# A change to a kernel

A Trainium2 kernel in raw Bass for eight cores. Each change is traced through the code before it is run; then its result is given, and at the end why.

## The inputs

From the reference program:

~~~python
D_MODEL = 1024
BATCH = 1
SEQ = 512
DEPTH = 1
N_META = 16
N_HEADS = 16
N_KV_HEADS = 4
HEAD_DIM = 64
Q_GROUP = N_HEADS // N_KV_HEADS
WINDOW = 128
BLOCK = 128
SSM_WIDTH = D_MODEL // 2
SSM_GROUP_CH = 16
SSM_GROUPS = SSM_WIDTH // SSM_GROUP_CH
SSM_STATE = 64
N_DIR = 2
DT_MIN = 1e-3
DT_MAX = 1e-1
D_FF = 2816
EPS = 1e-6
NEG = -1e30
ATTN_Q = N_HEADS * HEAD_DIM
ATTN_KV = N_KV_HEADS * HEAD_DIM
SPLITS = [ATTN_Q, ATTN_Q + ATTN_KV, ATTN_Q + 2 * ATTN_KV,
          ATTN_Q + 2 * ATTN_KV + SSM_WIDTH,
          ATTN_Q + 2 * ATTN_KV + SSM_WIDTH + D_MODEL]
IN_COLS = ATTN_Q + 2 * ATTN_KV + SSM_WIDTH + 2 * D_MODEL
kernel_name = "hybrid_s5_swa_macaron_encoder"
~~~

The reference program's inputs, by name, type and shape, before any split over the cores:

~~~text
x: float32 [1, 512, 1024]
meta_tokens: float32 [16, 1024]
ffn1_norm: float32 [1, 1024]
ffn1_w_gate: float32 [1, 1024, 2816]
ffn1_w_up: float32 [1, 1024, 2816]
ffn1_w_down: float32 [1, 2816, 1024]
mix_norm: float32 [1, 1024]
w_in: float32 [1, 1024, 4096]
ssm_lam_re: float32 [1, 2, 32, 64]
ssm_lam_im: float32 [1, 2, 32, 64]
ssm_log_dt: float32 [1, 2, 32]
ssm_b_re: float32 [1, 2, 32, 64, 16]
ssm_b_im: float32 [1, 2, 32, 64, 16]
ssm_c_re: float32 [1, 2, 32, 16, 64]
ssm_c_im: float32 [1, 2, 32, 16, 64]
ssm_d: float32 [1, 512]
ssm_w_glu: float32 [1, 512, 512]
attn_sink: float32 [1, 16]
w_branch_ssm: float32 [1, 512, 1024]
w_branch_attn: float32 [1, 1024, 1024]
w_out: float32 [1, 1024, 1024]
ffn2_norm: float32 [1, 1024]
ffn2_w_gate: float32 [1, 1024, 2816]
ffn2_w_up: float32 [1, 1024, 2816]
ffn2_w_down: float32 [1, 2816, 1024]
final_norm: float32 [1024]
~~~

## The kernel

This version passes the check below. Parts that the changes do not touch are left out, as marked.

~~~python
import math
from contextlib import ExitStack
import numpy as np
import concourse.bass as bass
from concourse import mybir
F32 = mybir.dt.float32
F32R = mybir.dt.float32r
ALU = mybir.AluOpType
ACT = mybir.ActivationFunctionType
AX = mybir.AxisListType
CORES = 8
P = 128
D = 1024
KD = D // P
SEQ, META = 512, 16
T = META + SEQ
OWN = SEQ // CORES
# ... lines 18 to 20 left out
FF = 2816
KF = FF // P
FH = KF // 2
# ... lines 24 to 26 left out
HEADS, KVH, DH, QG = 16, 4, 64, 4
WINDOW = 128
AHEAD = OWN + WINDOW
BLOCKS = (T - WINDOW - AHEAD) // OWN + 1
KEYS = AHEAD + BLOCKS * META + WINDOW
# ... lines 32 to 34 left out
SSM = GROUPS * CH
# ... lines 36 to 38 left out
NCH = T // CHUNK
OCH = OWN // CHUNK
PCH = 72
COL_Q, COL_K, COL_V = 0, HEADS * DH, (HEADS + KVH) * DH
COL_U = (HEADS + 2 * KVH) * DH
COL_GS = COL_U + SSM
COL_GA = COL_GS + D
# ... lines 46 to 50 left out
SLOTS, ADDED, MORE = 4, 3, 6
TILES = HEADS // 2
# ... lines 53 to 61 left out
C_U = 2 * (FH + KD)
C_K = C_U + 2
C_V = C_K + 1
C_Q = C_V + 1
C_GATE = C_Q + 4
C_GLU = C_GATE + 8
C_BA = C_GLU + 1
# ... lines 69 to 86 stand in the diff
    return [(i, c - SSM_AT - SSM_STAGES * i) for i in range(KS) if 0 <= c - SSM_AT - SSM_STAGES * i <= SSM_STAGES]
S_ADDED = SLOTS
S_HI = S_ADDED + ADDED
S_X = S_HI + 2
S_MORE = S_X + 1
S_SCAN = S_MORE + 2
S_KEYS = S_MORE + MORE + 1
N_SLOTS = S_KEYS + 1
OPENED = {S_HI: C_K, S_HI + 1: C_V, S_X: C_V, S_KEYS: C_GLU,
          **{n: C_U - 4 for n in range(S_ADDED, S_HI)}, **{n: C_Q + 7 for n in range(S_MORE, S_SCAN)},
          **{n: C_Q + 9 for n in range(S_SCAN, S_KEYS)}}
def slots():
    slot, before, last = [], [], {}
# ... lines 100 to 104 left out
        before.append(last.get(n, OPENED[n] if n in (S_HI, S_HI + 1, S_X) else None))
        last[n] = free[n] = c
    return slot, before
SLOT, BEFORE = slots()
# ... lines 109 to 121 left out
def after(eng, sem, n):
    if n > 0:
        eng.wait_ge(sem, n)
def build(nc, tokens, key_distance, ssm_mask, ffn1_norm, ffn1_w_gate, ffn1_w_up, ffn1_w_down, mix_norm, w_in,
# ... lines 126 to 128 left out
    with ExitStack() as ctx:
        def sb(name, shape, dt=F32, stack=ctx):
            return stack.enter_context(nc.sbuf_tensor(name, shape, dt))
        def sem(name):
            return ctx.enter_context(nc.semaphore(name))
        with ExitStack() as s0:
            xh = sb("xh", [P, KD, T], F32R, s0)
            xl = sb("xl", [P, KD, T], F32R, s0)
# ... lines 137 to 151 left out
        xn = dist_area[:, 0:KD * OWN].rearrange("p (k n) -> p k n", k=KD)
        sc = over_x(3, KEYS)
        y_row = over_x(2, 4 * P)
        pt = y_row[:, :, 0:KEYS].rearrange("p t (j n) -> p t j n", n=P)
# ... lines 156 to 164 left out
        ident = sb("ident", [P, P])
# ... lines 166 to 190 left out
        PS = ctx.enter_context(nc.psum_tensor("PS", [P, 8, 512], F32))
# ... lines 192 to 230 left out
            kT = sb("kT", [P, 2, T], stack=s2)
# ... lines 232 to 240 left out
        xo = sums[:, 0:KD * OWN].rearrange("p (k n) -> p k n", k=KD)
# ... lines 242 to 245 left out
        with ExitStack() as s2:
# ... lines 247 to 251 left out
            mg = sb("mg", [P, 2, 2, KD // 2, OWN], stack=s2)
            sqo = sb("sqo", [P, KD, OWN], stack=s2)
            yas = sb("yas", [P, KD, OWN], stack=s2)
            f1 = sb("f1", [P, 2, 4 * OWN], stack=s2)
# ... lines 256 to 259 left out
            more = sb("more", [P, MORE - 1, CW], stack=s2)
            ggs = sb("ggs", [P, KF, OWN], stack=s2)
# ... lines 262 to 274 left out
        w_hi, w_lo, chunk_done = sem("w_hi"), sem("w_lo"), sem("chunk_done")
        half_loaded = sem("half_loaded")
        x_tr, x_copied = sem("x_tr"), sem("x_copied")
        norms = [{k: sem(f"{k}_{n}") for k in ("sq_ready", "xh_ready", "sum_ready", "xl_ready", "ssq_mm", "var_ready",
# ... lines 279 to 285 left out
        u_mm, u_ready, k_mm, k_ready, v_ready = (sem(n) for n in ("u_mm", "u_ready", "k_mm", "k_ready", "v_ready"))
# ... lines 287 to 294 left out
        ev_ready, tr_mm, gates_ev, gates_sig = sem("ev_ready"), sem("tr_mm"), sem("gates_ev"), sem("gates_sig")
        (s_mm, biased, negm_ready, exp_done, p_ready, t_mm, pt_act, xk_ready, rk_mm, rk_ready, pv_mm, yas_ready, dist_in) = (
            sem(n) for n in ("s_mm", "biased", "negm_ready", "exp_done", "p_ready", "t_mm", "pt_act", "xk_ready", "rk_mm", "rk_ready",
                             "pv_mm", "yas_ready", "dist_in"))
        glu_sig, ysf_ready, mg_ready = (sem(n) for n in ("glu_sig", "ysf_ready", "mg_ready"))
        own = [{k: sem(f"own_{k}_{n}") for k in ("sq_ready", "ssq_mm", "var_ready", "rstd_ready", "xn_ready")}
               for n in (2, 3)]
        silu2, gg2 = sem("silu2"), sem("gg2")
# ... lines 303 to 305 left out
        def tile(t):
            return slice(t * P, min((t + 1) * P, T))
        def x_bank(k):
            return k + 1 if k < KD - 1 else 2
        def pair_of(bank):
            return PS[:, bank:bank + 2, 0:HALF]
        def in_halves(row):
            return row.rearrange("p (a n) -> p a n", a=2)
        def ssm_banks(c):
            part = c % (FH + KD)
            if part >= FH:
                return [2, 3, 6, 7]
            first = 4 * (1 - (c // (FH + KD) * FH + part) % 2)
            return [first, first + 1, first + 2, first + 3]
# ... lines 320 to 326 stand in the diff
        def of_keys(row):
            blocks = row[..., AHEAD:KEYS - WINDOW].rearrange("p (b n) -> p b n", n=META)
            return row[..., 0:AHEAD], blocks, row[..., KEYS - WINDOW:KEYS]
        def words(c):
            return FH * P if c < C_U and c % (FH + KD) >= FH else CW
# ... lines 332 to 335 left out
        def raw(c):
            n = SLOT[c]
            if n < S_ADDED:
                return ring[:, n]
            if n < S_HI:
                return added[:, n - S_ADDED] if n < S_HI - 1 else prm_slot
            if n < S_X:
                return wh_slot[:, n - S_HI]
            if n < S_MORE:
                return x_slot[:]
            if n == S_KEYS:
                return keys_slot[:]
            return more_in[:, (n - S_MORE) // 2] if n in (S_MORE, S_SCAN) else more[:, n - S_MORE - (1 if n < S_SCAN else 2)]
# ... lines 349 to 356 left out
        def kview(w):
            return w.rearrange("(k p) n -> p k n", p=P)
        @block.sync
        def _(sp):
            def weight_chunk(c, parts, first_half=None):
                if BEFORE[c] is not None:
                    sp.wait_ge(chunk_done, BEFORE[c] + 1)
                elif S_ADDED <= SLOT[c] < S_HI:
                    all_kept(sp)
                elif S_MORE <= SLOT[c] < S_SCAN:
# ... lines 367 to 372 stand in the diff
                    sp.dma_start(*first_half).then_inc(half_loaded, 16)
                for dst, src in parts:
                    sp.dma_start(dst, src).then_inc(w_loaded[SLOT[c]], LOAD // len(parts))
                if c == DIST_AFTER:
                    for b in (0, 1):
                        for dst, src in zip(of_keys(dist[b * OWN:(b + 1) * OWN, :]), key_pieces(key_distance)):
                            sp.dma_start(dst, src).then_inc(dist_in, 16)
            def cols_of(c, first, n, w, k0, nk, col):
                return (raw(c)[:, first:first + nk * n].rearrange("p (k n) -> p k n", k=nk),
                        kview(w)[:, k0:k0 + nk, col:col + n])
            for half in (0, 1):
                cols = slice(half * D // 2, (half + 1) * D // 2)
                sp.dma_start(x_nat[0:REST, FULL, cols], tokens[FULL * P:T, cols]).then_inc(x_loaded[half], 16)
                sp.dma_start(x_nat[:, 0:FULL, cols], tokens[0:FULL * P, cols].rearrange("(t p) n -> p t n", p=P)
                             ).then_inc(x_loaded[half], 16)
            for half in (0, 1):
                for f in range(half * FH, (half + 1) * FH):
                    c = c_up(f)
                    parts = [cols_of(c, 0, P, ffn1_w_gate[0], 0, KD, f * P),
                             cols_of(c, KD * P, P, ffn1_w_up[0], 0, KD, f * P)]
                    if c == 0:
                        weight_chunk(c, parts[1:], parts[0])
                    else:
                        weight_chunk(c, parts)
                for m in range(KD):
                    c = c_down(half, m)
                    weight_chunk(c, [cols_of(c, 0, P, ffn1_w_down[0], half * FH, 6, m * P),
# ... lines 400 to 439 stand in the diff
                    weight_chunk(c, [cols_of(c, 0, D, ffn2_w_down[0], 2 * j, 2, 0)])
                else:
                    weight_chunk(c, [cols_of(c, D, D, ffn2_w_down[0], 2 * j + 1, 1, 0)],
                                 cols_of(c, 0, D, ffn2_w_down[0], 2 * j, 1, 0))
            for h, part in enumerate(HALVES):
                sp.wait_ge(own[1]["xn_ready"], h + 1)
                sp.dma_start(out.rearrange("k p n -> p k n")[:, part], xn[:, part]).then_inc(stored, 16)
            sp.wait_ge(stored, 32)
        @block.gpsimd
        def _(pool):
# ... lines 450 to 498 left out
            def token_rstd(n):
                pool.wait_ge(norms[n]["var_ready"], 1)
                pool.tensor_tensor(rcol[:, 0:FULL + 1], var[:], expo[:].to_broadcast([P, FULL + 1]), ALU.pow
                                   ).then_inc(norms[n]["rcol_ready"], 1)
# ... lines 503 to 513 left out
            for k in range(KD):
                pool.wait_ge(norms[0]["sq_ready"], k + 1)
# ... lines 516 to 614 left out
            pool.wait_ge(chunk_done, C_U)
# ... lines 616 to 626 left out
            pool.wait_ge(chunk_done, C_V + 1)
# ... lines 628 to 644 left out
        def _(pe):
            def chunk_ready(c):
                if c < C_Q:
                    pe.wait_ge(w_hi, c + 2)
                    pe.wait_ge(w_lo, c + 2)
                else:
# ... lines 651 to 661 stand in the diff
                                            xt[:, k, a * HALF:(a + 1) * HALF],
                                            start=k == 0 and n == 0, stop=k == nk - 1 and n == 2)
# ... lines 664 to 675 stand in the diff
                for j in range(4):
                    o = TR_COL[b] + j * OWN
                    for h in (0, 1):
                        cols = slice((2 * j + h) * OWN, (2 * j + h + 1) * OWN)
                        ins = pe.matmul(PS[half_of(h), TR_BANK[b], o:o + OWN], ev[:, b % 2, cols], fold[:], start=True, stop=True)
                ins.then_inc(tr_mm, 1)
            def sum_squares(n):
                s = norms[n]
                pe.wait_ge(s["sum_ready"], KD + 1)
                for t in range(FULL + 1):
                    cols = tile(t)
# ... lines 687 to 705 left out
            def ssm_kernels(c):
                banks = ssm_banks(c)
# ... lines 708 to 720 left out
            def ssm_lags(c, h):
                banks = ssm_banks(c)
# ... lines 723 to 739 left out
            def up_chunk(f):
# ... lines 741 to 751 left out
                if f == 1:
                    pe.wait_ge(norms[0]["var_ready"], 1)
# ... lines 754 to 773 left out
                def beside(step):
# ... lines 775 to 779 left out
                if f == 1:
                    pe.wait_ge(norms[0]["rstd_ready"], 1)
                stand(4 * b + 2, c, KD, KD, xh, xl, beside=beside).then_inc(chunk_done, 1)
            def down_chunk(half, m):
# ... lines 784 to 791 left out
                def beside(step):
# ... lines 793 to 798 left out
                stand(down_bank(half, m), c, 0, FH, gh, gl, gl_ready if m == 0 else None, half * FH, beside
                      ).then_inc(chunk_done, 1)
# ... lines 801 to 820 left out
            for j in (0, 1):
                c = C_U + j
                chunk_ready(c)
                for t in (0, 1):
                    bt = 2 * j + t
# ... lines 826 to 832 stand in the diff
                    if bt == 1:
                        spread_rstd(1)
                        pe.wait_ge(norms[1]["rstd_ready"], 1)
# ... lines 836 to 842 stand in the diff
                back = slice(T - WINDOW, T)
                of_hi, of_lo = ((xh[:, :, 0:P], xl[:, :, 0:P]), xk, (xh[:, :, back], xl[:, :, back]))[t]
                for k in range(KD):
                    for n, (xt, w) in enumerate(((of_hi, hi(C_V)), (of_hi, left(C_V)), (of_lo, hi(C_V)))):
                        ins = pe.matmul(PS[:, bank, o:o + nv], xt[:, k, :],
# ... lines 848 to 866 stand in the diff
                pe.wait_ge(u_in[i // 2], 16 * CHUNK)
                after(pe, sin_ev, 6 * i)
                for ri, bank in ((0, 6), (1, 0)):
                    for g in range(GB):
                        for part in (F, B):
                            ins = pe.matmul(PS[part, bank + g // 4, (g % 4) * NCH:(g % 4 + 1) * NCH],
                                            w1b[par][:, ri, g, part], U[:, i * GB + g, :], start=True, stop=True)
                    ins.then_inc(sin_mm, 1)
            def ssm_output(i):
                par = i % 2
                pe.wait_ge(toep_in[par], 16 * (i // 2 + 1))
                pe.wait_ge(u_own_ready, 1)
                for h in (0, 1):
                    four = slice(4 * h, 4 * h + 4)
                    q = 2 * par + h
                    pe.matmul(PS[q * 32:(q + 1) * 32, Y_BANK[i // 2], :],
                              u_own[:, i * GB + 4 * h:i * GB + 4 * h + 4, :].rearrange("p g k -> p (g k)"),
                              toep[:, par, four, :].rearrange("p g n -> p (g n)"), start=True, stop=True)
                if i == 0:
                    pe.wait_ge(q_ready, 2)
                pe.wait_ge(c_paired, i + 1)
                pe.wait_ge(ahead_ready, i + 1)
                for m in (0, 1):
                    for n, c in enumerate((0, 0, 1, 2)):
                        for j in range(GB // 2):
                            ins = pe.matmul(PS[2 * CH * j:2 * CH * (j + 1), 4, i * OWN:(i + 1) * OWN],
                                            c_pair[:, c, j, m:m + 2, :].rearrange("p q c -> p (q c)"),
                                            W[:, n, 2 * j + m].rearrange("p t k -> p (t k)"),
                                            start=m == 0 and n == 0, stop=m == 1 and n == 3)
                ins.then_inc(y_mm, 1)
            def turn_y(n):
                pe.wait_ge(y_rows, n + 1)
                for t in range(CHUNK):
                    for h in (0, 1):
                        o = PS[h * OWN:(h + 1) * OWN, 5, n * P:(n + 1) * P].rearrange("p (r t k) -> p r t k", r=2, t=CHUNK)
                        ins = pe.matmul(o[:, :, t, :], y_row[:, n, t * 4 * CH:(t + 1) * 4 * CH], row_pick[:, h::2, :],
                                        start=True, stop=True)
                ins.then_inc(y_turned, 1)
            def scores(t):
                a, b, rp = t // 4, t // 2 % 2, t % 2
                part = slice(b * DH, (b + 1) * DH)
                if t == 0:
                    pe.wait_ge(sin_ev, 6 * KS)
                after(pe, biased, t - 3)
                q = qT[part, a, 2 * rp:2 * rp + 2, :].rearrange("p r n -> p (r n)")
                for dst, keys in zip(of_keys(PS[:, score_bank(t), 0:KEYS]), key_pieces(kT[part, a])):
                    ins = pe.matmul(dst, q, keys, start=True, stop=True)
                ins.then_inc(s_mm, 1)
            def turn_probs(t):
# ... lines 916 to 922 stand in the diff
                if t == 0:
                    pe.wait_ge(y_ev, 2)
                pe.wait_ge(pt_act, t + 1)
                dims = slice((2 * a + b) * DH, (2 * a + b + 1) * DH)
                for j in range(KTILES):
                    for r in (0, 1):
                        own = slice(r * OWN, (r + 1) * OWN)
                        ins = pe.matmul(PS[own, 4, t * OWN:(t + 1) * OWN], vt[:, j, dims], pt[:, t % 2, j, own],
# ... lines 931 to 934 left out
            ssm_input(0)
            chunk_ready(C_V)
            pe.wait_ge(k_ready, 2)
            pe.wait_ge(xk_ready, 1)
            for n, row in enumerate((rk, rstd_b[0:1, T - WINDOW:T])):
                ins = pe.matmul(PS[:, 5, 256 + n:257 + n], row, ones[0:1, 0:1], start=True, stop=True)
            ins.then_inc(rk_mm, 1)
            for t in range(KTILES):
                ins = value_tile(t)
# ... lines 944 to 986 stand in the diff
                    chunk_ready(C_GLU)
                    stream(ACC_BANK[B_GLU], C_GLU, lambda j: z[:, j * OWN:(j + 1) * OWN], KS, True, True
                           ).then_inc(chunk_done, 1)
                turn_probs(t)
            values(TILES - 1)
# ... lines 992 to 1048 stand in the diff
                                 start=j == 0, stop=j == KF // 2 - 1)
            for j in range(KF // 2 - 1):
                pe.wait_ge(gg2, j // 2 + 1)
                chunk_ready(C_DOWN2 + j)
                for n in (0, 1):
                    down_part(j, 0, n)
# ... lines 1055 to 1063 stand in the diff
            chunk_ready(C_END - 1)
            down_part(last, 1, 0).then_inc(down2_half, 1)
            down_part(last, 1, 1).then_inc(chunk_done, 1)
            for n in (0, 1):
                turn(B_DOWN2 + n)
            for h, part in enumerate(HALVES):
                pe.wait_ge(own[1]["sq_ready"], h + 1)
                for k in range(part.start, part.stop):
                    ins = pe.matmul(PS[0:OWN, 5, 0:1], sqo[:, k, :], ones[:, 0:1], start=k == 0, stop=k == KD - 1)
            ins.then_inc(own[1]["ssq_mm"], 1)
            pe.wait_ge(own[1]["rstd_ready"], 1)
# ... lines 1075 to 1077 left out
        def _(act):
            def tn(k):
                return prm[:, k]
            def split_hi(c):
                after(act, chunk_done, c - 1)
                act.wait_ge(w_loaded[SLOT[c]], LOAD * FILLS[c])
                act.activation(hi(c)[:, 0:words(c)], raw(c)[:, 0:words(c)], ACT.Copy).then_inc(w_hi, 1)
            def evacuate(b):
                if b == B_DOWN2:
                    act.wait_ge(down2_half, 1)
                else:
                    act.wait_ge(chunk_done, BLOCK_END[b] + 1)
                after(act, tr_mm, b - 1)
                dst, src = ev[:, b % 2], PS[:, ACC_BANK[b], :]
                if b < B_GATE:
                    dst = dst.rearrange("p (r b d) -> p r b d", b=2, r=QG)
                    src = src.rearrange("p (b r d) -> p r b d", b=2, r=QG)
                act.activation(dst, src, ACT.Copy).then_inc(ev_ready, 1)
            def norm_hi(n, k, ready, count):
                act.wait_ge(ready, count)
                act.activation(xh[:, k, :], hT[:, k, :], ACT.Copy, scale=gains[:, n, k:k + 1]
                               ).then_inc(norms[n]["xh_ready"], 1)
# ... lines 1100 to 1103 left out
            def rstd_out(n):
                act.wait_ge(norms[n]["bcast_mm"], 1)
                act.activation(rstd_b[:, 0:FULL * P], PS[:, 6, :], ACT.Copy)
                act.activation(rstd_b[:, FULL * P:T], PS[:, 7, 0:REST], ACT.Copy).then_inc(norms[n]["rstd_ready"], 1)
            def ssm_kernels(c, stages):
                banks = ssm_banks(c)
                for i, stage in ssm_slots(c):
# ... lines 1111 to 1116 left out
                    if stage == 4:
                        act.wait_ge(w1t_mm, i + 1)
                        after(act, w1_kept, 16 * i)
                        for ri in (0, 1):
                            act.activation(w1[:, ri].rearrange("p (a g) n -> p a (g n)", a=2),
                                           PS[:, banks[2 * ri]:banks[2 * ri] + 2, :], ACT.Copy).then_inc(w1_ev, 1)
                    if stage == 6:
                        act.wait_ge(lag_mm, i + 1)
                        after(act, lag0_ready, i)
                        act.activation(lag0, PS[:, banks[2], 0:P], ACT.Copy).then_inc(lag_ev, 1)
# ... lines 1127 to 1219 left out
            def state_inputs(i):
                after(act, sx_ready, i - 1)
                for ri, bank in ((0, 6), (1, 0)):
                    act.wait_ge(sin_mm, 2 * i + ri + 1)
                    def src(part):
                        return PS[part, bank:bank + 2, 0:4 * NCH].rearrange("p a (g k) -> p a g k", g=4)
                    def dst(part, cols):
                        return sin_[part, i % 2, ri, :, cols].rearrange("p (a g) k -> p a g k", a=2)
                    act.activation(dst(F, slice(0, NCH - OCH)), src(F)[:, :, :, OCH:NCH], ACT.Copy).then_inc(sin_ev, 1)
                    act.activation(dst(F, slice(NCH - OCH, NCH)), src(F)[:, :, :, 0:OCH], ACT.Copy).then_inc(sin_ev, 1)
                    act.activation(dst(B, slice(None, None, -1)), src(B), ACT.Copy).then_inc(sin_ev, 1)
            def queries(a):
                act.wait_ge(tr_mm, a + 1)
                act.activation(qT[:, a].rearrange("p r n -> p (r n)"), PS[:, 4, TR_COL[a]:TR_COL[a] + QG * OWN], ACT.Copy,
                               scale=DH ** -0.5).then_inc(q_ready, 1)
            def gates_out(n):
                act.wait_ge(tr_mm, B_GATE + n + 1)
                act.activation(gsig[:, 4 * n:4 * (n + 1), :].rearrange("p m n -> p (m n)"),
                               PS[:, TR_BANK[B_GATE + n], 0:4 * OWN], ACT.Copy).then_inc(gates_ev, 1)
            def y_out(n):
# ... lines 1240 to 1246 left out
                act.activation(y1[:, n * P:(n + 1) * P], PS[:, 4, n * P:(n + 1) * P], ACT.Copy).then_inc(y_ev, 1)
# ... lines 1248 to 1252 left out
            def values_out():
                act.wait_ge(rk_mm, 1)
                act.wait_ge(chunk_done, C_V + 1)
                act.activation(rcol[:, FULL + 1:FULL + 3], PS[:, 5, 256:258], ACT.Copy).then_inc(rk_ready, 1)
                act.wait_ge(rk_ready, 1)
                for t in range(KTILES):
                    bank, o = value_at(t)
                    ins = act.activation(vt[:, t, :], PS[:, bank, o:o + KVH * DH], ACT.Copy, scale=value_rstd(t))
                ins.then_inc(v_ready, 1)
            state_inputs(0)
# ... lines 1263 to 1292 stand in the diff
                if t == TILES - 1:
                    evacuate(B_GLU)
            act.wait_ge(pv_mm, TILES)
            act.activation(yas[:], PS[:, 4, :].rearrange("p (m n) -> p m n", m=KD), ACT.Copy).then_inc(yas_ready, 1)
            act.wait_ge(tr_mm, B_GLU + 1)
            act.activation(sig[:].rearrange("p b n -> p (b n)"), PS[:, 5, KS * OWN:2 * KS * OWN], ACT.Sigmoid).then_inc(glu_sig, 1)
# ... lines 1299 to 1309 stand in the diff
        def _(ve):
            link = Chain(ve, dve_chain)
            def as_f32(ap):
                return ap.bitcast(F32)
            def tt(o, x0, x1, op):
# ... lines 1315 to 1328 left out
            def norm_start(n):
                ve.memset(ssum, 0.0).then_inc(norms[n]["sum_ready"], 1)
            def norm_step(n, k):
# ... lines 1332 to 1338 left out
                ve.scalar_tensor_tensor(out=xl[:, k, :], in0=hT[:, k, :], scalar=gains[:, n, k:k + 1],
                                        in1=as_f32(xh[:, k, :]), op0=ALU.mult, op1=ALU.subtract
                                        ).then_inc(s["xl_ready"], 1)
# ... lines 1342 to 1384 left out
            def own_lag0(i):
                ve.wait_ge(lag_ev, i + 1)
                after(ve, toep_kept, 16 * CHUNK * i)
                own = tmp[:, 0, 0:P]
# ... lines 1389 to 1582 left out
            for i in range(KS):
                scan(i)
                if i == 0:
                    ve.wait_ge(chunk_done, C_V + 1)
# ... lines 1587 to 1592 left out
            def maxima(t):
                ve.wait_ge(s_mm, t + 1)
# ... lines 1595 to 1603 left out
            def normalised(t):
# ... lines 1605 to 1607 left out
                ve.tensor_scalar(sc[:, t % 3], sc[:, t % 3], den[:, t:t + 1], None, ALU.mult).then_inc(p_ready, 1)
# ... lines 1609 to 1632 left out
            for h in (0, 1):
                ve.wait_ge(tr_mm, B_BS + h + 1)
# ... lines 1635 to 1637 left out
                ve.tensor_tensor(mg[:, h, 0], mg[:, h, 0], mg[:, h, 1], ALU.add).then_inc(mg_ready, 1)
# ... lines 1639 to 1642 left out
            def own_var(n, tokens_in):
                ve.wait_ge(own[n]["ssq_mm"], 1)
                ve.tensor_scalar(var_o[0:tokens_in], PS[0:tokens_in, 5, 0:1], 1.0 / D, EPS, ALU.mult, ALU.add
                                 ).then_inc(own[n]["var_ready"], 1)
            for h, part in enumerate(HALVES):
                ve.wait_ge(tr_mm, B_OUT + h + 1)
                link(ve.tensor_tensor(h_own[:, part], h_own[:, part],
                                      PS[:, 4 + h, 0:4 * OWN].rearrange("p (m n) -> p m n", m=KD // 2), ALU.add))
                own_gained(0, part).then_inc(own[0]["xn_ready"], 1)
# ... lines 1652 to 1664 stand in the diff
                ve.wait_ge(tr_mm, b - 1)
                ve.wait_ge(own[0]["rstd_ready"], 1)
# ... lines 1667 to 1675 stand in the diff
                                             in0=PS[:, 6 + h, 0:4 * OWN].rearrange("p (m n) -> p m n", m=KD // 2),
                                             op0=ALU.mult, op1=ALU.add))
                ve.tensor_tensor(sqo[:, part], h_own[:, part], h_own[:, part], ALU.mult).then_inc(own[1]["sq_ready"], 1)
            for part in HALVES:
                link(own_gained(1, part))
            own_var(1, OWN)
            ve.wait_ge(bcast_o_mm, 1)
            for part in HALVES:
                ve.tensor_tensor(xn[:, part], xn[:, part], PS[:, 4, 0:OWN].unsqueeze(1).to_broadcast([P, KD // 2, OWN]),
                                 ALU.mult).then_inc(own[1]["xn_ready"], 1)
# ... lines 1686 to 1689 left out
def key_distances(core):
    first = META + OWN * core
# ... lines 1692 to 1694 left out
def scan_mask(core):
    first = META + OWN * core
    later = first + CHUNK * np.arange(OCH, NCH) < T
    rows = np.ones((2, NCH), np.float32)
    rows[0, 0:NCH - OCH] = ~later
    rows[1, 0:NCH - OCH] = later[::-1]
    return np.repeat(rows, STATE, axis=0)
def kernel(**inputs):
# ... lines 1703 to 1709 left out
    for core in range(CORES):
        first = META + OWN * core
# ... lines 1712 to 1722 left out
~~~

## The check

Each version is built for the chip and then run in the instruction-level simulator with its race detector on. The run must end, and the outputs must be finite and agree with the reference within bounds. A version can fail by a data race, a semaphore race, a deadlock, NaN or inf, wrong values, a read of memory that it has not written, or a refusal by the build. The simulator fills memory that was never written with NaN and refuses most reads of bytes that still belong to an earlier tile.

## Change 1, to the kernel above

~~~diff
--- before.py
+++ after.py
@@ -69,18 +69,23 @@
 C_BS = C_BA + 4
 C_OUT = C_BS + 2
 C_UP2 = C_OUT + 4
-UP2 = FF // 256
-WIDE = UP2 // 2
-C_DOWN2 = C_UP2 + 2 * UP2
+REM = FF - 2 * D
+C_DOWN2 = C_UP2 + 24
 C_END = C_DOWN2 + KF // 2
 B_Q, B_GATE, B_GLU, B_BA, B_BS, B_OUT, B_UP2 = 0, 2, 6, 7, 9, 11, 13
+UP2 = 11
+PAIRS = 6
 B_DOWN2 = B_UP2 + UP2
-ACC_BANK = [2, 3, 3, 3, 3, 3, 3, 1, 2, 3, 0, 1, 2] + [j % 2 for j in range(UP2)] + [2, 3]
-TR_BANK = [4, 4, 3, 3, 3, 3, 5, 6, 7, 6, 7, 4, 5] + [4 + j % 2 for j in range(UP2)] + [6, 7]
-BLOCK_END = ([C_Q + 2 * n + 1 for n in range(6)] + [C_GLU, C_BA + 1, C_BA + 3, C_BS, C_BS + 1, C_OUT + 2, C_OUT + 3]
-             + [C_UP2 + 2 * j + 1 for j in range(UP2)] + [C_END - 1] * 2)
-Y_BANK = [5, 2]
+ACC_BANK = [2, 3, 2, 3, 2, 3, 3, 1, 2, 3, 0, 1, 2] + [0, 1, 2, 3] * 2 + [0, 2, 1] + [0, 3]
+TR_BANK = [4, 4, 2, 3, 2, 3, 5, 6, 7, 6, 7, 4, 5] + [4, 5, 6, 7] * 2 + [4, 6, 5] + [6, 7]
+BLOCK_END = ([C_Q + 3] * 2 + [C_GATE + 3] * 2 + [C_GATE + 7] * 2 + [C_GLU] + [C_BA + 3] * 2 + [C_BS, C_BS + 1]
+             + [C_OUT + 3] * 2 + [C_UP2 + c for c in (3, 3, 7, 7, 11, 11, 15, 15, 19, 23, 23)] + [C_END - 1] * 2)
+Y_BANK = [5, 7]
 TR_COL = [0, 256, 0, 0, 0, 0, 256, 256, 256, 0, 0, 0, 0] + [0] * UP2 + [0, 0]
+def gate_block(p):
+    return B_UP2 + (4 * (p // 2) + p % 2, 8, 10)[max(0, p - 3)]
+def up_block(p):
+    return B_UP2 + (4 * (p // 2) + p % 2 + 2, 9, 10)[max(0, p - 3)]
 SSM_AT, SSM_STAGES = 6, 7
 MADE = [*range(1, KS), 0]
 def ssm_slots(c):
@@ -320,7 +325,7 @@
         def down_bank(half, m):
             return 4 * ((m + 1 + half) % 2)
         def score_bank(t):
-            return (0, 6, 1, 7)[t % 4]
+            return (0, 6, 1)[t % 3]
         def key_pieces(row):
             blocks = row[..., AHEAD:AHEAD + BLOCKS * OWN].rearrange("p (b n) -> p b n", n=OWN)[:, :, 0:META]
             return row[..., 0:AHEAD], blocks, row[..., T - WINDOW:T]
@@ -367,6 +372,8 @@
                     sp.wait_ge(sin_mm, 2 * KS)
                 elif S_SCAN <= SLOT[c] < S_KEYS:
                     sp.wait_ge(y_mm, KS)
+                    if SLOT[c] == S_KEYS - 1:
+                        sp.wait_ge(s_mm, TILES // 2)
                 elif SLOT[c] == S_KEYS:
                     sp.wait_ge(pv_mm, TILES)
                 if first_half is not None:
@@ -400,40 +407,31 @@
                                      cols_of(c, 6 * P, P, ffn1_w_down[0], half * FH + 6, FH - 6, m * P)])
             win = w_in[0]
             def own_weights(c):
-                n, k = (c - C_Q) // 2, (c - C_Q) % 2
-                weight_chunk(c, [cols_of(c, 0, 512, win, 4 * k, 4, (COL_Q, COL_Q + 512, COL_GS, COL_GS + 512, COL_GA,
-                                                                   COL_GA + 512)[n])])
+                n, k = (c - C_Q) // 4, (c - C_Q) % 4
+                weight_chunk(c, [cols_of(c, 0, D, win, 2 * k, 2, (COL_Q, COL_GS, COL_GA)[n])])
             for j in (0, 1):
                 c = C_U + j
-                weight_chunk(c, [cols_of(c, t * KD * P, P, win, 0, KD, COL_U + (2 * j + t) * P) for t in (0, 1)])
+                weight_chunk(c, [cols_of(c, 0, 2 * P, win, 0, KD, COL_U + 2 * j * P)])
                 if j == 0:
                     for c in range(C_Q, C_Q + ADDED):
                         own_weights(c)
-            weight_chunk(C_K, [cols_of(C_K, a * KD * P, P, win, 0, KD, COL_K + a * P) for a in (0, 1)])
+            weight_chunk(C_K, [cols_of(C_K, 0, 2 * P, win, 0, KD, COL_K)])
             weight_chunk(C_V, [cols_of(C_V, 0, KVH * DH, win, 0, KD, COL_V)])
             for c in range(C_Q + ADDED, C_GLU):
                 own_weights(c)
             weight_chunk(C_GLU, [cols_of(C_GLU, 0, SSM, ssm_w_glu[0], 0, KS, 0)])
-            for n in (0, 1):
-                for a in (0, 1):
-                    c = C_BA + 2 * n + a
-                    weight_chunk(c, [cols_of(c, 0, 512, w_branch_attn[0], 4 * a, 4, n * 512)])
+            for k in range(4):
+                weight_chunk(C_BA + k, [cols_of(C_BA + k, 0, D, w_branch_attn[0], 2 * k, 2, 0)])
             for n in (0, 1):
                 c = C_BS + n
                 weight_chunk(c, [cols_of(c, 0, 512, w_branch_ssm[0], 0, KS, n * 512)])
-            for k in (0, 1):
-                for n in (0, 1):
-                    c = C_OUT + 2 * k + n
-                    weight_chunk(c, [cols_of(c, 0, 512, w_out[0], 4 * k, 4, n * 512)])
-            for j in range(UP2 - 1):
-                for k in (0, 1):
-                    c = C_UP2 + 2 * j + k
-                    weight_chunk(c, [cols_of(c, 0, 512, (ffn2_w_gate[0], ffn2_w_up[0])[j % 2], 4 * k, 4, j // 2 * 512)])
-            for k in (0, 1):
-                c = C_UP2 + 2 * (UP2 - 1) + k
-                rows = raw(c).rearrange("p (k q n) -> p k q n", k=4, q=2)
-                weight_chunk(c, [(rows[:, :, q, :], kview(w)[:, 4 * k:4 * k + 4, WIDE * 512:FF])
-                                 for q, w in enumerate((ffn2_w_gate[0], ffn2_w_up[0]))])
+            for k in range(4):
+                weight_chunk(C_OUT + k, [cols_of(C_OUT + k, 0, D, w_out[0], 2 * k, 2, 0)])
+            for n in range(6):
+                for k in range(4):
+                    c = C_UP2 + 4 * n + k
+                    weight_chunk(c, [cols_of(c, 0, D if n < 4 else REM, (ffn2_w_gate[0], ffn2_w_up[0])[n % 2], 2 * k, 2,
+                                             n // 2 * D)])
             for j in range(KF // 2):
                 c = C_DOWN2 + j
                 if c < C_END - 1:
@@ -651,11 +649,11 @@
                     pe.wait_ge(w_loaded[SLOT[c]], LOAD * FILLS[c])
             def half_of(k):
                 return slice(k % 2 * OWN, (k % 2 + 1) * OWN)
-            def stand(bank, c, t0, nk, x_hi, x_lo, ready=None, from_k=0, beside=None):
+            def stand(bank, c, t0, nk, x_hi, x_lo, ready=None, from_k=0, beside=None, every=1):
                 for k in range(nk):
                     if ready is not None:
                         pe.wait_ge(ready, from_k + k + 1)
-                    cols = slice((t0 + k) * P, (t0 + k + 1) * P)
+                    cols = slice((t0 + every * k) * P, (t0 + every * k + 1) * P)
                     for n, (w, xt) in enumerate(((hi(c), x_hi), (hi(c), x_lo), (left(c), x_hi))):
                         for a in (0, 1):
                             ins = pe.matmul(PS[:, bank + a, 0:HALF], w[:, cols],
@@ -664,12 +662,18 @@
                         if beside is not None and 3 * k + n < 3 * nk - 1:
                             beside(3 * k + n)
                 return ins
-            def stream(bank, c, x, nk, first, last, turned_between=None):
+            def stream(bank, c, x, nk, first, last):
                 for k in range(nk):
-                    if turned_between is not None and k == nk // 2:
-                        turn(turned_between)
                     ins = pe.matmul(PS[half_of(k), bank, :], x(k), raw(c)[:, k * 512:(k + 1) * 512],
                                     start=first and k < 2, stop=last and k >= nk - 2)
+                return ins
+            def wide(banks, c, x, k0, width=D, to=0):
+                for n, bank in enumerate(banks):
+                    cols = slice(n * 512, min((n + 1) * 512, width))
+                    o = to if cols.stop - cols.start < 512 else 0
+                    for k in (0, 1):
+                        ins = pe.matmul(PS[half_of(k), bank, o:o + cols.stop - cols.start], x(2 * k0 + k),
+                                        raw(c)[:, k * width + cols.start:k * width + cols.stop], start=k0 == 0, stop=k0 == 3)
                 return ins
             def turn(b):
                 pe.wait_ge(ev_ready, b + 1)
@@ -826,7 +830,7 @@
                     if bt == 2:
                         pe.wait_ge(norms[1]["ssq_mm"], 1)
                         pe.wait_ge(norms[1]["var_ready"], 1)
-                    stand(2 * bt, c, t * KD, KD, xh, xl, norms[1]["xl_ready"] if bt == 0 else None
+                    stand(2 * bt, c, t, KD, xh, xl, norms[1]["xl_ready"] if bt == 0 else None, every=2
                           ).then_inc(chunk_done if t else u_mm, 1)
                     if bt == 0:
                         sum_squares(1)
@@ -836,7 +840,7 @@
             chunk_ready(C_K)
             for a in (0, 1):
                 pe.wait_ge(u_ready, a + 1)
-                stand(2 * a, C_K, a * KD, KD, xh, xl).then_inc(chunk_done if a else k_mm, 1)
+                stand(2 * a, C_K, a, KD, xh, xl, every=2).then_inc(chunk_done if a else k_mm, 1)
             nv = KVH * DH
             def value_tile(t):
                 bank, o = value_at(t)
@@ -848,19 +852,19 @@
                                         w[:, k * nv:(k + 1) * nv], start=k == 0 and n == 0, stop=k == KD - 1 and n == 2)
                 return ins
             def turn_own(n):
+                if n == 0:
+                    pe.wait_ge(v_ready, 1)
                 if n == 1:
                     pe.wait_ge(q_ready, 1)
                 turn(B_Q + n)
             def own_chunk(n, k):
-                c = C_Q + 2 * n + k
+                c, b = C_Q + 4 * n + k, B_Q + 2 * n
                 chunk_ready(c)
-                if k == 0:
-                    if n == 1:
-                        pe.wait_ge(v_ready, 1)
-                    if n == 2:
-                        pe.wait_ge(ev_ready, B_Q + 2)
-                    after(pe, gates_ev, n - 2)
-                stream(ACC_BANK[B_Q + n], c, lambda j: xo[:, 4 * k + j, :], 4, k == 0, k == 1).then_inc(chunk_done, 1)
+                if k == 0 and n == 1:
+                    pe.wait_ge(ev_ready, B_Q + 2)
+                if k == 0 and n == 2:
+                    pe.wait_ge(gates_ev, 2)
+                wide(ACC_BANK[b:b + 2], c, lambda j: xo[:, j, :], k).then_inc(chunk_done, 1)
             def ssm_input(i):
                 par = i % 2
                 after(pe, w1_in[par], 16 * ((i + 1) // 2))
@@ -916,7 +920,7 @@
                 pe.wait_ge(p_ready, t + 1)
                 after(pe, pt_act, t)
                 for j in range(KTILES):
-                    ins = pe.transpose(PS[:, 2, tile(j)], sc[:, t % 3, tile(j)], ident[:])
+                    ins = pe.transpose(PS[:, 7, tile(j)], sc[:, t % 3, tile(j)], ident[:])
                 ins.then_inc(t_mm, 1)
             def values(t):
                 a, b = t // 4, t // 2 % 2
@@ -944,43 +948,39 @@
             ins.then_inc(chunk_done, 1)
             pe.wait_ge(xo_ready, 1)
             ssm_input(1)
-            own_chunk(0, 0)
-            own_chunk(0, 1)
+            for k in range(4):
+                own_chunk(0, k)
+            ssm_input(2)
+            turn_own(0)
             own_chunk(1, 0)
-            turn_own(0)
+            turn_own(1)
             own_chunk(1, 1)
-            ssm_input(2)
-            turn_own(1)
-            own_chunk(2, 0)
-            own_chunk(2, 1)
             ssm_output(0)
+            ssm_input(3)
+            own_chunk(1, 2)
+            own_chunk(1, 3)
+            ssm_output(1)
             turn_own(2)
-            ssm_input(3)
-            own_chunk(3, 0)
-            own_chunk(3, 1)
-            ssm_output(1)
             turn_own(3)
-            own_chunk(4, 0)
-            own_chunk(4, 1)
-            ssm_output(2)
             scores(0)
             scores(1)
-            turn_own(4)
+            own_chunk(2, 0)
+            ssm_output(2)
             scores(2)
-            scores(3)
+            own_chunk(2, 1)
             turn_y(0)
             ssm_output(3)
             for t in range(TILES):
-                if t + 4 < TILES:
-                    scores(t + 4)
+                if t == 0:
+                    turn_y(1)
+                if t + 3 < TILES:
+                    scores(t + 3)
                 if t:
                     values(t - 1)
-                else:
-                    turn_y(1)
                 if t < 2:
-                    own_chunk(5, t)
-                if t == 2:
-                    turn_own(5)
+                    own_chunk(2, 2 + t)
+                if t in (2, 3):
+                    turn_own(2 + t)
                 if t == TILES - 2:
                     pe.wait_ge(z_ready, 1)
                     pe.wait_ge(gates_ev, 4)
@@ -992,57 +992,54 @@
             turn(B_GLU)
             pe.wait_ge(yas_ready, 1)
             pe.wait_ge(biased, TILES)
-            for n in (0, 1):
-                b = B_BA + n
-                for a in (0, 1):
-                    c = C_BA + 2 * n + a
-                    chunk_ready(c)
-                    stream(ACC_BANK[b], c, lambda j: yas[:, a * QG + j, :], QG, a == 0, a == 1).then_inc(chunk_done, 1)
-                    if n == 1 and a == 0:
-                        turn(b - 1)
+            for k in range(4):
+                chunk_ready(C_BA + k)
+                wide(ACC_BANK[B_BA:B_BA + 2], C_BA + k, lambda j: yas[:, j, :], k).then_inc(chunk_done, 1)
             pe.wait_ge(ysf_ready, 1)
             for n in (0, 1):
                 b = B_BS + n
                 chunk_ready(C_BS + n)
                 stream(ACC_BANK[b], C_BS + n, lambda j: ysf[:, j, :], KS, True, True).then_inc(chunk_done, 1)
-                if n == 0:
-                    turn(b - 1)
-                    turn(b)
-            for k in (0, 1):
-                pe.wait_ge(mg_ready, k + 1)
-                for n in (0, 1):
-                    c = C_OUT + 2 * k + n
-                    chunk_ready(c)
-                    stream(ACC_BANK[B_OUT + n], c, lambda j: mg[:, k, 0, j, :], 4, k == 0, k == 1,
-                           B_OUT if k == 1 and n == 1 else None).then_inc(chunk_done, 1)
-                    if k == 0 and n == 0:
-                        turn(B_BS + 1)
+                turn(B_BA + n)
+            turn(B_BS)
+            for k in range(4):
+                pe.wait_ge(mg_ready, k // 2 + 1)
+                chunk_ready(C_OUT + k)
+                wide(ACC_BANK[B_OUT:B_OUT + 2], C_OUT + k, lambda j: mg[:, j // 4, 0, j % 4, :], k).then_inc(chunk_done, 1)
+                if k == 0:
+                    turn(B_BS + 1)
+            turn(B_OUT)
             turn(B_OUT + 1)
             def up_sum_squares():
                 pe.wait_ge(own[0]["sq_ready"], 1)
                 for a in (0, 1):
                     ins = pe.matmul(PS[a * OWN:(a + 1) * OWN, 5, 0:1], ssq_o[:], ones[:, 0:1], start=True, stop=True)
                 ins.then_inc(own[0]["ssq_mm"], 1)
-            def turn_up(j):
-                if j % 2 == 0:
-                    after(pe, silu2, j // 2)
-                else:
-                    after(pe, gg2, j // 2)
-                turn(B_UP2 + j)
-            for j in range(UP2):
-                b = B_UP2 + j
-                for k in (0, 1):
-                    c = C_UP2 + 2 * j + k
+            def turn_gate(p):
+                after(pe, silu2, p - 1)
+                turn(gate_block(p))
+            def turn_up(p):
+                after(pe, gg2, p - 1)
+                turn(up_block(p))
+            for n in range(6):
+                b = B_UP2 + (2 * n if n < 4 else 4 + n)
+                banks = ACC_BANK[b:b + 2] if n < 4 else (ACC_BANK[b], ACC_BANK[B_UP2 + UP2 - 1])
+                for k in range(4):
+                    c = C_UP2 + 4 * n + k
                     chunk_ready(c)
-                    if k == 0 and j >= 2:
-                        pe.wait_ge(ev_ready, b - 1)
-                    if j == 0:
-                        pe.wait_ge(own[0]["xn_ready"], k + 1)
-                    stream(ACC_BANK[b], c, lambda i: xn[:, 4 * k + i, :], 4, k == 0, k == 1).then_inc(chunk_done, 1)
-                    if k == 0 and j == 1:
+                    if k == 0 and n >= 2:
+                        pe.wait_ge(ev_ready, (B_UP2 + 2, B_UP2 + 4, B_UP2 + 6, B_UP2 + 8)[n - 2])
+                    if n == 0 and k % 2 == 0:
+                        pe.wait_ge(own[0]["xn_ready"], k // 2 + 1)
+                    wide(banks, c, lambda i: xn[:, i, :], k, D if n < 4 else REM, n % 2 * 256).then_inc(chunk_done, 1)
+                    if n == 0 and k == 2:
                         up_sum_squares()
-                    if j and k == (1 if j == 1 else 0):
-                        turn_up(j - 1)
+                    if k < 2 and n in (1, 3):
+                        turn_gate(n - 1 + k)
+                    if k < 2 and n in (2, 4):
+                        turn_up(n - 2 + k)
+                    if k == 0 and n == 5:
+                        turn_gate(4)
             def down_part(j, k, n):
                 return pe.matmul(PS[half_of(k), ACC_BANK[B_DOWN2 + n], :], ggs[:, 2 * j + k, :],
                                  raw(C_DOWN2 + j)[:, k * D + n * 512:k * D + (n + 1) * 512],
@@ -1055,9 +1052,11 @@
                     ins = down_part(j, 1, n)
                 ins.then_inc(chunk_done, 1)
                 if j == 0:
-                    turn_up(UP2 - 1)
+                    turn_up(4)
+                if j == 1:
+                    turn_gate(5)
             last = KF // 2 - 1
-            pe.wait_ge(gg2, WIDE + 1)
+            pe.wait_ge(gg2, PAIRS)
             pe.wait_ge(half_loaded, 32)
             down_part(last, 0, 0)
             down_part(last, 0, 1)
@@ -1263,30 +1262,29 @@
             values_out()
             state_inputs(1)
             evacuate(B_Q)
+            evacuate(B_Q + 1)
             queries(0)
-            evacuate(B_Q + 1)
             state_inputs(2)
             queries(1)
+            state_inputs(3)
             evacuate(B_GATE)
-            gates_out(0)
-            state_inputs(3)
             evacuate(B_GATE + 1)
             y_out(0)
+            gates_out(0)
             gates_out(1)
-            evacuate(B_GATE + 2)
             exps(0)
-            gates_out(2)
             y_out(1)
             for t in range(TILES):
                 if t + 1 < TILES:
                     exps(t + 1)
                 if t == 2:
+                    evacuate(B_GATE + 2)
                     evacuate(B_GATE + 3)
-                if t == 3:
-                    gates_out(3)
+                if t in (3, 4):
+                    gates_out(t - 1)
                 act.wait_ge(t_mm, t + 1)
                 after(act, pv_mm, t - 1)
-                act.activation(pt[:, t % 2].rearrange("p j n -> p (j n)"), PS[:, 2, 0:KEYS], ACT.Copy).then_inc(pt_act, 1)
+                act.activation(pt[:, t % 2].rearrange("p j n -> p (j n)"), PS[:, 7, 0:KEYS], ACT.Copy).then_inc(pt_act, 1)
                 if t == 1:
                     act.wait_ge(gelu_arg, 1)
                     act.activation(arg[:], arg[:], ACT.Exp, scale=-GELU_SCALE).then_inc(gelu_exp, 1)
@@ -1299,11 +1297,11 @@
             act.activation(gsig, gsig, ACT.Sigmoid).then_inc(gates_sig, 1)
             for b in (B_BA, B_BA + 1, B_BS, B_BS + 1, B_OUT, B_OUT + 1):
                 evacuate(b)
-            for j in range(WIDE + 1):
-                act.wait_ge(tr_mm, B_UP2 + 2 * j + 1)
-                after(act, gg2, j - 1)
-                gate = slice(0, 4 * OWN if j < WIDE else 2 * OWN)
-                act.activation(f1[:, j % 2, gate], PS[:, TR_BANK[B_UP2 + 2 * j], gate], ACT.Silu).then_inc(silu2, 1)
+            for p in range(PAIRS):
+                act.wait_ge(tr_mm, gate_block(p) + 1)
+                after(act, gg2, p - 1)
+                gate = slice(0, 4 * OWN if p < PAIRS - 1 else 2 * OWN)
+                act.activation(f1[:, p % 2, gate], PS[:, TR_BANK[gate_block(p)], gate], ACT.Silu).then_inc(silu2, 1)
             for n in (0, 1):
                 evacuate(B_DOWN2 + n)
         @block.vector
@@ -1652,13 +1650,13 @@
             link(ve.tensor_tensor(sqo[:], h_own[:], h_own[:], ALU.mult))
             ve.tensor_reduce(ssq_o[:], sqo[:].rearrange("p k n -> p n k"), AX.X, ALU.add).then_inc(own[0]["sq_ready"], 1)
             own_var(0, PAIR)
-            def gate_up(j):
-                n = 4 if j < WIDE else 2
-                up = (B_UP2 + 2 * j + 1, slice(0, 4 * OWN)) if j < WIDE else (B_UP2 + 2 * j, slice(2 * OWN, 4 * OWN))
-                ve.wait_ge(silu2, j + 1)
-                ve.wait_ge(tr_mm, up[0] + 1)
-                ve.tensor_tensor(ggs[:, 4 * j:4 * j + n].rearrange("p m n -> p (m n)"), f1[:, j % 2, 0:n * OWN],
-                                 PS[:, TR_BANK[up[0]], up[1]], ALU.mult).then_inc(gg2, 1)
+            def gate_up(p):
+                n = 4 if p < PAIRS - 1 else 2
+                up = slice(0, 4 * OWN) if p < PAIRS - 1 else slice(2 * OWN, 4 * OWN)
+                ve.wait_ge(silu2, p + 1)
+                ve.wait_ge(tr_mm, up_block(p) + 1)
+                ve.tensor_tensor(ggs[:, 4 * p:4 * p + n].rearrange("p m n -> p (m n)"), f1[:, p % 2, 0:n * OWN],
+                                 PS[:, TR_BANK[up_block(p)], up], ALU.mult).then_inc(gg2, 1)
             def evacuate(j):
                 b = B_UP2 + j
                 ve.wait_ge(chunk_done, BLOCK_END[b] + 1)
@@ -1667,9 +1665,11 @@
                 ve.tensor_scalar(ev[:, b % 2], PS[:, ACC_BANK[b], :], rstd_o[:, 0:1], None, ALU.mult).then_inc(ev_ready, 1)
             for j in range(UP2):
                 evacuate(j)
-                if j and j % 2 == 0:
-                    gate_up(j // 2 - 1)
-            gate_up(WIDE)
+                if j in (5, 9):
+                    gate_up((j - 5) // 2)
+                    gate_up((j - 5) // 2 + 1)
+            gate_up(4)
+            gate_up(5)
             for h, part in enumerate(HALVES):
                 ve.wait_ge(tr_mm, B_DOWN2 + h + 1)
                 link(ve.scalar_tensor_tensor(out=h_own[:, part], in1=h_own[:, part], scalar=0.5,
~~~

### Trace

1. The hunks, in order:
   - Constants: 2048-word chunks become two k-rows by 1024 columns. UP2 blocks go to banks 0-3 with turns in 4-7, `Y_BANK` is [5, 7], and `gate_block`/`up_block` are new.
   - `score_bank` now has three banks.
   - Slot `S_KEYS - 1` gains a wait on `s_mm`.
   - The loads of own, U, K, BA, OUT and UP2 weights are reshaped.
   - `stand` gains `every`, and `wide` is added.
   - The `v_ready` wait moves, and probabilities turn in bank 7.
   - PE order changes for own, SSM and score work, then for the branch, OUT and UP2 work.
   - ACT order changes, including SiLU over six pairs.
   - DVE `gate_up` and its placement change.

2. U and K layouts. `cols_of(c, 0, 2 * P, win, 0, KD, ...)` puts row k at k*256. `stand(..., t, KD, ..., every=2)` takes columns (t+2k)*128 = k*256+t*128, and K does the same with a. Both match, and 8*256 = 2048 words is the old size.

3. `wide` indices. Chunk k0 holds rows 2*k0 and 2*k0+1, and k picks `raw[:, k*width + ...]` and `x(2*k0+k)`. At width 1024 the ranges are 0:512 and 512:1024. At REM = 768 they are 0:512 and 512:768, with o = 0 for n = 4 and 256 for n = 5. Start is at k0 == 0, separately for the two partition halves, which lie in different quadrants. Does n = 5's start on bank 1 damage n = 4's result there? The Trainium skill's PSUM page says that `first_mm` clears bits and not data. n = 4's group is finished, so its 256 columns survive.

4. Block mapping. `gate_block` gives offsets 0,1,4,5,8,10 and `up_block` gives 2,3,6,7,9,10. Pair 5 reads gate columns 0:128 and up columns 128:256 of the turned block 10. The turn puts column tile j at j*64, so gate tiles are 0,1 and up tiles 2,3. `ggs[20:22]` is correct.

5. UP2 accumulator reuse. n = 2 waits `ev_ready` for offsets 0,1 (banks 0,1). n = 3 waits for offsets 2,3, n = 4 for 4,5, and n = 5 for 6,7 (bank 2). Bank 1 is shared by n = 4 and n = 5 in disjoint columns and is read only after chunk 23. DOWN2 writes banks 0 and 3: offset 8 was evacuated before `turn_gate(4)`, offset 7 before n = 5. These are ordered.

6. UP2 turn banks. `turn_gate(2)` overwrites bank 4 after `silu2` >= 1, and `turn_gate(3)` bank 5 after 2. `turn_up(2)` overwrites bank 6 after `gg2` >= 1. `turn_gate(4)` waits for 3, `turn_up(4)` for `gg2` 3, and `turn_gate(5)` for `silu2` 4. DOWN2 turns use banks 6,7 after `gg2` 6. Turn order is 0,1,...,10, so `tr_mm` counts blocks correctly.

7. Can UP2 stall? DVE runs evacuations 0-5, pairs 0,1, evacuations 6-9, pairs 2,3, evacuation 10, pairs 4,5. Evacuation 5 needs chunk 11 and block 3 turned, both inside n = 2. Pair 1 needs the same turn and `silu2` 2. Evacuation 9 needs chunk 23 and `tr_mm` 21. PE reaches chunk 23 needing only `silu2` 3, which ACT gives with `gg2` 1. Evacuation 10 needs `tr_mm` 22, from `turn_gate(4)`. `turn_up(4)` needs `gg2` 3, already reachable, and DOWN2 j = 1 needs `gg2` 1. Pair 5 needs `tr_mm` 24, from `turn_gate(5)` after j = 1. No cycle.

8. `v_ready`. Old `own_chunk(1, 0)` on bank 3 waited for it. New `own_chunk(0, k)` writes banks 2,3 without it, while `turn_own(0)` into bank 4 waits. Are value tiles in bank 3? `value_at` is left out. The printed `rk` at bank 5, columns 256:258, fits three 256-column tiles filling bank 4 and half of bank 5, but does not prove it. K's banks 2,3 are covered by `k_ready` 2. No fault is shown.

9. Gates. Blocks 2,3 accumulate in banks 2,3 after `ev_ready` 2, then turn into the same banks after their own evacuation. `own_chunk(2, 0)` waits `gates_ev` 2. Blocks 4,5 turn at t = 2,3 after ACT evacuates at its t = 2, needing chunk `C_GATE + 7`, done at PE t = 1. GLU's bank 3 waits `gates_ev` 4, which comes at ACT t = 4, before PE t = 6. ACT's `y_out(0)` stood before `gates_out(1)` previously too, and the third own group still waits on two gates.

10. Bank 7. `ssm_output(2)` follows `scores(0)`, which waits `sin_ev` 6*KS, so state inputs are read. The first probability turn follows `turn_y(1)`, which waits `y_rows` 2. Later turns wait `pt_act`.

11. Score banks. `scores(t)` still has `after(pe, biased, t - 3)`, but with three banks it overwrites tile t-3 and needs `biased` >= t-2. Does another wait supply the missing count? For `scores(3)`, `turn_y(1)` now comes first. It needs `y_rows` 2, apparently raised in ACT's `y_out(1)`, which follows `exps(0)`, after DVE's bias and maximum of tile 0. For `scores(t + 3)`, `turn_probs(t - 1)` came first and waited `p_ready` >= t. If DVE takes `maxima(t)` before `normalised(t - 1)`, as ACT's `exps(t + 1)` ahead of copy t and the three-deep `sc` suggest, `biased` is t+1. The DVE loop is left out, so this is probable, not proved.

12. Slots. `scores(3)` now follows `ssm_output(3)`, so `y_mm` no longer implies four scores done. The new `s_mm` >= 4 wait replaces that for the last slot. Before `scores(3)` PE needs chunks through `C_Q + 9`, the same limit the `y_mm` wait already had, so SP does not block it. `ssm_input(3)` still follows `C_Q + 5`. Whether another S_SCAN slot overlaps first-half keys or queries is in left-out lines.

13. Branch and OUT. BA banks 1,2 follow `biased` 8 and the gate reads. BS uses banks 3,0. OUT on 1,2 follows both BA turns. BS's evacuation needs BA turned, which PE does after the first BS stream. `mg_ready` 2 is awaited only at k = 2, after `turn(B_BS + 1)`. UP2's banks follow both OUT turns.

14. Weighing. Layout, counts and the UP2 pipeline all close. The riskiest new access is `scores(t + 3)` into a three-bank ring under a wait one count short. `turn_y(1)` for the first trip and `wait_ge(p_ready, t + 1)` in `turn_probs` for the others most likely close it. If the left-out DVE order differs, the first failure would be a data race. The forecast is a pass.

Verdict before the run: it passes the check (chance of passing: 73 in 100).

### Result

The version passed the check.

## Why change 1 passed

A near version failed with a data race:

~~~text
RaceCondition: Single-core race (core 0)
READ(kT) without proper synchronization with prior op WRITE(more) that updates w_loaded16 to 32, but this READ only waited on w_loaded16 >= 0. The prior op is SDMA packets on HWDGE queue of SP (qSPDynamicHW) engines 0,1,2,3,4,5,6,7,8,9,10,11,12,13,14,15 (#116 on engine 0).
Prior Instruction I-239 :  SP DMACopy wait:S[y_mm]>=4 out=[dt.float32@more_set+8192:[[10240, 128], [1024, 2], [1, 1024]]] in=[dt.float32@in_ffn2_w_gate_set+2162688:[[2816, 128], [360448, 2], [1, 1024]]] queue=qSPDynamicHW mode=Copy oob_is_err=True cce_op=AluOpType.bypass single_packet=False ant_dge_precooked=True  update:S[w_loaded16]+=32
[cut]
~~~

From that version to this one:

~~~diff
--- before.py
+++ after.py
@@ -373,4 +373,6 @@
                 elif S_SCAN <= SLOT[c] < S_KEYS:
                     sp.wait_ge(y_mm, KS)
+                    if SLOT[c] == S_KEYS - 1:
+                        sp.wait_ge(s_mm, TILES // 2)
                 elif SLOT[c] == S_KEYS:
                     sp.wait_ge(pv_mm, TILES)
@@ -1015,5 +1017,5 @@
                 ins.then_inc(own[0]["ssq_mm"], 1)
             def turn_gate(p):
-                after(pe, silu2, p - 1 if p < 5 else p - 1)
+                after(pe, silu2, p - 1)
                 turn(gate_block(p))
             def turn_up(p):
~~~

The place that could most easily have broken is `scores(3)` against the load into slot `S_KEYS - 1`. That slot is 16. It is `more[:, 4]`, words 8192 to 10239 of each partition, memory that the message shows is shared with `kT`.

The load waits for `y_mm` >= 4. In the passing kernel `scores(3)` stood before `ssm_output(3)`, so the fourth `y_mm` count, raised by a later PE matmul, also covered scores 0 to 3. The TensorE skill page states that matmuls complete in program order. The change moves `scores(3)` into the loop at t = 0, after `ssm_output(3)` and `turn_y(1)`, so `y_mm` 4 no longer covers it. `sp.wait_ge(s_mm, TILES // 2)` asks for 4 score tiles, exactly those with `t // 4` = 0, which read the first half of `kT`.

The near version lacks that line. Its message shows the gate-weight load waiting only on `S[y_mm]>=4` while `kT` is read. Source offset 2162688 is row 768, so the chunk is `C_UP2 + 3`. The printed part of the message gives the reader no id. The repair identifies it as `scores(3)`: scores 0 to 2 stand before `ssm_output(3)` and are covered by `y_mm` 4, and the added wait covers only one score tile more.

The new wait closes no cycle: PE needs chunks only through `C_Q + 9` before `scores(3)`, and SP issues those earlier. The other differing line, in `turn_gate`, gives `p - 1` either way and is inert.

The trace in hindsight. The forecast was right. Step 12 reached the deciding place: "`y_mm` no longer implies four scores done", with `s_mm` >= 4 as the replacement. Step 14 nevertheless ranked the three-bank score ring as the riskiest access.

Step 7 is false in "needing only `silu2` 3". Before chunk 23 PE also passes `turn_up(2)` and `turn_up(3)`, which need `gg2` 1 and 2. DVE supplies both after evacuation 5, so the absence of a cycle stands.

Steps 8, 11 and 12 rested on left-out lines: `value_at`, the DVE order of `maxima` and `normalised`, and the overlap of other slots. For this simulator the pass settles that none of them races; on a chip they are not run.

To carry over. When a reordering moves a reader of reused memory behind the instruction whose semaphore gates the overwriting load, check that the load also waits for a count that covers the last such reader (here, one raised by that reader or by a later PE matmul), and that the instruction raising it needs no chunk queued behind the load.
